# A change to a kernel

A Trainium2 kernel in raw Bass. Each change is traced through the code before it is run; then its result is given, and at the end why.

## The inputs

From the reference program:

~~~python
D_MODEL = 1024
BATCH = 1
SEQ = 512
DEPTH = 2
CTX_LEN = 256
GRID_W = 64
POOL_WINDOWS = (2, 4, 8, 16)
POOL_GROUPS = len(POOL_WINDOWS)
POOL_GROUP_DIM = D_MODEL // 8
POOL_DIM = POOL_GROUPS * POOL_GROUP_DIM
MLA_HEADS = 8
QK_NOPE = 64
QK_ROPE = 32
V_DIM = 64
Q_LORA = D_MODEL // 4
KV_LORA = D_MODEL // 8
QK_DIM = QK_NOPE + QK_ROPE
KV_OFF = POOL_DIM + Q_LORA
MIX_IN = POOL_DIM + Q_LORA + KV_LORA + QK_ROPE
MIX_OUT = POOL_DIM + MLA_HEADS * V_DIM
ROPE_THETA = 10000.0
Q_BLOCK = 128
CONV_WIDTH = 31
N_EXPERTS = 16
EXPERT_FF = D_MODEL
CAPACITY_FACTOR = 2
EPS = 1e-6
N_EVEN = (DEPTH + 1) // 2
N_ODD = DEPTH // 2
kernel_name = "hybrid_pool_mla_conformer_ecmoe_dit"
_drawn_inputs = setup_inputs
def setup_inputs(seed: int = 0) -> dict:
    key = jax.random.key(seed)
    ks = jax.random.split(key, 32)
    nrm = lambda k, shape, s: jax.random.normal(k, shape, jnp.float32) * s
    D, L = D_MODEL, DEPTH
    return {
        "x": nrm(ks[0], (BATCH, SEQ, D), 1.0),
        "c": nrm(ks[1], (BATCH, D), 1.0),
        "ctx": nrm(ks[2], (BATCH, CTX_LEN, D), 1.0),
        "c_ctx": nrm(ks[3], (D,), 1.0),
        "ada_w": nrm(ks[4], (L, D, 6 * D), 0.5 * D ** -0.5),
        "ada_b": nrm(ks[5], (L, 6 * D), 0.02),
        "norm1_g": 1.0 + nrm(ks[6], (L, D), 0.02),
        "norm2_g": 1.0 + nrm(ks[7], (L, D), 0.02),
        "mix_w_in": nrm(ks[8], (N_EVEN, D, MIX_IN), D ** -0.5),
        "pool_w": nrm(ks[9], (N_EVEN, POOL_GROUPS, POOL_GROUP_DIM, POOL_GROUP_DIM), POOL_GROUP_DIM ** -0.5),
        "pool_scale": 1.0 + nrm(ks[10], (N_EVEN, POOL_DIM), 0.1),
        "q_norm_g": 1.0 + nrm(ks[11], (N_EVEN, Q_LORA), 0.02),
        "kv_norm_g": 1.0 + nrm(ks[12], (N_EVEN, KV_LORA), 0.02),
        "w_uq": nrm(ks[13], (N_EVEN, Q_LORA, MLA_HEADS * QK_DIM), Q_LORA ** -0.5),
        "w_ukv": nrm(ks[14], (N_EVEN, KV_LORA, MLA_HEADS * (QK_NOPE + V_DIM)), KV_LORA ** -0.5),
        "mix_w_out": nrm(ks[15], (N_EVEN, MIX_OUT, D), MIX_OUT ** -0.5),
        "conv_w_pw1": nrm(ks[16], (N_ODD, D, 2 * D), D ** -0.5),
        "conv_b_pw1": nrm(ks[17], (N_ODD, 2 * D), 0.02),
        "conv_w_dw": nrm(ks[18], (N_ODD, CONV_WIDTH, D), CONV_WIDTH ** -0.5),
        "conv_b_dw": nrm(ks[19], (N_ODD, D), 0.02),
        "conv_ln_g": 1.0 + nrm(ks[20], (N_ODD, D), 0.02),
        "conv_ln_b": nrm(ks[21], (N_ODD, D), 0.02),
        "conv_w_pw2": nrm(ks[22], (N_ODD, D, D), D ** -0.5),
        "conv_b_pw2": nrm(ks[23], (N_ODD, D), 0.02),
        "router_w": nrm(ks[24], (L, D, N_EXPERTS), D ** -0.5),
        "exp_wg": nrm(ks[25], (L, N_EXPERTS, D, EXPERT_FF), D ** -0.5),
        "exp_wu": nrm(ks[26], (L, N_EXPERTS, D, EXPERT_FF), D ** -0.5),
        "exp_wd": nrm(ks[27], (L, N_EXPERTS, EXPERT_FF, D), EXPERT_FF ** -0.5),
        "final_g": 1.0 + nrm(ks[28], (D,), 0.02),
    }
def setup_inputs(seed=0):
    import zlib
    import numpy as np
    out = dict(_drawn_inputs(seed))
    spreads = {}
    factors = {'ctx': 6.266,
     'c_ctx': 2.984,
     'norm1_g': 8.0,
     'norm2_g': 6.322,
     'q_norm_g': 8.0,
     'kv_norm_g': 8.0,
     'conv_b_pw1': 28.027,
     'conv_b_dw': 26.583,
     'conv_ln_g': 37.239,
     'conv_ln_b': 53.746,
     'conv_b_pw2': 28.82,
     'final_g': 7.479}
    for name, (base, spread) in spreads.items():
        noise = np.random.default_rng([zlib.crc32(name.encode()), seed]).standard_normal(out[name].shape)
        drawn = base * np.exp(spread * noise) if base else spread * noise
        out[name] = __import__('jax').numpy.asarray(drawn.astype(out[name].dtype))
    for name, factor in factors.items():
        out[name] = (out[name] * factor).astype(out[name].dtype)
    return out
~~~

## The kernel

This version passes the check below. Parts that the changes do not touch are left out, as marked.

~~~python
import concourse.bass as bass
from concourse import mybir
from contextlib import ExitStack
D = 1024
N = 512
NCTX = 256
T = N // 128
CT = NCTX // 128
KT = T + CT
K8 = D // 128
HEADS = 8
NOPE = 64
# ... lines 13 to 21 left out
CONVW = 31
HALO = CONVW // 2
EXPERTS = 16
PAIRS = EXPERTS // 2
CAP = 2 * N // EXPERTS
SCALE = float(QK) ** -0.5
EPS = 1e-6
SLOTS = 6
# ... lines 30 to 38 stand in the diff
    o += [("cT", (k,), "VS"[k % 2]) for k in range(K8 // 2)]
    o += [("xT", (k,), "VS"[k % 2]) for k in range(K8)]
    o += [("zlat", (4,), "V"), ("zlat", (5,), "V"), ("zlat", (0,), "V"), ("latT", (4,), "S"),
          ("zpool", (0,), "S"), ("latT", (5,), "S"), ("zlat", (1,), "V"), ("latT", (0,), "S"),
          ("zpool", (1,), "S"), ("zlat", (2,), "V"), ("latT", (1,), "S"), ("zpool", (2,), "S"),
          ("zlat", (3,), "V"), ("latT", (2,), "S"), ("zpool", (3,), "S"), ("latT", (3,), "S")]
# ... lines 45 to 54 stand in the diff
        o += [(kind, (t, 0), "V")]
        if t:
            o += [("hT", (t - 1, 0), "V"), ("hT", (t - 1, 1), "S")]
# ... lines 58 to 88 stand in the diff
PLACES = {(n >= IN_L1, kind, args): n for n, (kind, args, _) in enumerate(ITEMS)}
def place(layer, kind, *args):
# ... lines 91 to 126 stand in the diff
    def __call__(self, ins):
        self.n += 1
        ins.then_inc(self.sem, 1)
        self.eng.wait_ge(self.sem, self.n)
def build(nc, x_in, c_in, ctx_in, cctx_in, ada_w, ada_b, norm1_g, norm2_g, mix_w_in, pool_w, pool_scale,
# ... lines 132 to 138 left out
    with stack:
        def sb(name, shape):
            return stack.enter_context(nc.sbuf_tensor(name, shape, fp32))
        def sem(name):
            return stack.enter_context(nc.semaphore(name))
# ... lines 144 to 146 left out
        hT = sb("hT", [128, K8, N])
        consts = sb("consts", [128, 128 + 64 + 2])
        ident, iota, pick = consts[:, 0:128], consts[:, 128:192], consts[:, 192:194]
        ones = sb("ones", [128, 128])
# ... lines 151 to 153 left out
        cond = sb("cond", [128, K8, 32])
# ... lines 155 to 159 left out
        g1_row = sb("g1_row", [128, D])
        g2_row = sb("g2_row", [128, D])
        dwT = sb("dwT", [128, K8, CONVW])
# ... lines 163 to 172 left out
        ARENA = 11450
        arena = sb("arena", [128, ARENA])
# ... lines 175 to 189 left out
        cut = carver(0)
# ... lines 191 to 208 left out
        exps = cut(2, KT * 128)
        exps_flat = exps.rearrange("p a b -> p (a b)")
# ... lines 211 to 217 stand in the diff
        pT = hT_flat[:, 4 * N:4 * N + 2 * KT * 128].rearrange("p (a b) -> p a b", a=2)
        diffT = hT_flat[:, 4 * N:6 * N].rearrange("p (a b) -> p a b", a=2)
# ... lines 220 to 222 left out
        cut = carver(0)
# ... lines 224 to 232 left out
        cut = carver(ROUTE)
        aff = cut(T, EXPERTS)
        shifted = cut(T, EXPERTS)
        slot_of = cut(T, EXPERTS)
        aff_cols = cut(3, T)
        top8 = cut(8)
        cut = carver(0)
# ... lines 240 to 246 stand in the diff
        tap_diag = cut(2, PE_TAPS, 128)
        sig = cut(2, N)
        ln_sq = cut(2, N)
        odd_taps = cut(2, N)
        shift = cut(N)
# ... lines 252 to 259 stand in the diff
        slot_in = [sem(f"slot_in{q}") for q in range(SLOTS)]
        moe_used = sem("moe_used")
        ones_set, cond_ready, filled, drained_v, drained_s = map(
            sem, ("ones_set", "cond_ready", "filled", "drained_v", "drained_s"))
        drained = {"V": drained_v, "S": drained_s}
        v_chain, s_chain, p_chain = sem("v_chain"), sem("s_chain"), sem("p_chain")
        ssq_ready, rstd_ready, xn_ready, x_updated = map(sem, ("ssq_ready", "rstd_ready", "xn_ready", "x_updated"))
        cols_ready, diag_ready = sem("cols_ready"), sem("diag_ready")
# ... lines 268 to 270 left out
        max_step, scores_ready, bias_ready, exp_done, pT_ready, pT_drained, o_ready, recip_done, o_done = map(
            sem, ("max_step", "scores_ready", "bias_ready", "exp_done", "pT_ready", "pT_drained", "o_ready", "recip_done",
                  "o_done"))
        aff_exp_done, aff_ready, slots_ready = map(
            sem, ("aff_exp_done", "aff_ready", "slots_ready"))
        onehot_built, xs_filled, xs_drained_v, xs_drained_s, gT_filled, gT_drained = map(
            sem, ("onehot_built", "xs_filled", "xs_drained_v", "xs_drained_s", "gT_filled", "gT_drained"))
# ... lines 278 to 284 stand in the diff
            sem, ("ln_root_done", "scaled", "swish_done", "bias_in", "bias_added"))
        final_in, out_ready, out_done = sem("final_in"), sem("out_ready"), sem("out_done")
        block = stack.enter_context(nc.Block())
        NORM = {("n1", 0): 0, "ctx": 4, ("n2", 0): 6, ("n1", 1): 10, ("n2", 1): 14, "final": 18}
        def column(v):
            return v.rearrange("(p k) -> p k", k=K8)
        def slot(g):
            return ring[:, g % SLOTS, :]
        @block.sync
        def _(sp):
            sp.dma_start(cond_raw[:, 0, :], column(c_in[0, :])).then_inc(cond_in, 16)
            sp.dma_start(cond_raw[:, 1, :], column(cctx_in)).then_inc(cond_in, 16)
            sp.dma_start(consts[:, :], small_tab).then_inc(consts_in, 16)
            sp.dma_start(x[:, :, :], x_in[0, :, :].rearrange("(t p) d -> p t d", p=128)).then_inc(x_arrived, 16)
# ... lines 299 to 309 stand in the diff
                assert len(parts) == 1 + (g in TWO_DMAS)
                if g >= SLOTS:
                    slot_free(g)
# ... lines 313 to 319 stand in the diff
            at = 0
            for v in (b_pw1[0, :], b_dw[0, :], ln_g[0, :], ln_b[0, :], pool_scale[0, :], q_norm_g[0, :], kv_norm_g[0, :]):
                n = v.shape[0] // 128
                sp.dma_start(vec_rows[at:at + n, :], v.rearrange("(c p) -> c p", p=128)).then_inc(params_in, 16)
# ... lines 324 to 338 left out
            sp.dma_start(rope_q, rope_tab[:, 0:N]).then_inc(attn_w_in, 16)
            sp.dma_start(rope_k.rearrange("p a t r -> p (a t r)"), rope_tab[:, N:N + 2 * T * ROPE])\
              .then_inc(attn_w_in, 16)
            sp.dma_start(uq, w_uq[0, :, :].rearrange("(k p) n -> p k n", p=128)).then_inc(attn_w_in, 16)
            sp.dma_start(ukv, w_ukv[0, :, :]).then_inc(attn_w_in, 16)
# ... lines 344 to 358 stand in the diff
                    w = (exp_wg, exp_wu, exp_wd)[q // 4]
                    src = w[l, :, :, :].rearrange("(g e) (p k) n -> g p e (k n)", e=2, k=K8)
# ... lines 361 to 363 left out
                    else:
                        sp.wait_ge(moe_used, j * 12 + (MOE_GRANULES * l + q - SLOTS + 1))
                    sp.dma_start(ring[:, s, :].rearrange("p (e n) -> p e n", e=2),
                                 src[j, :, :, 2 * D * (q % 4):2 * D * (q % 4 + 1)]).then_inc(slot_in[s], 16)
# ... lines 368 to 370 left out
            for q in range(4):
                g = G_PW1 + q
# ... lines 373 to 382 stand in the diff
            for t in range(T):
                sp.wait_ge(out_ready, t + 1)
                sp.dma_start(out[0, t * 128:(t + 1) * 128, :], xn[:, t, :]).then_inc(out_done, 16)
            sp.wait_ge(out_done, 16 * T)
        @block.tensor
        def _(pe):
# ... lines 389 to 392 left out
            def drained_through(n, engines="VS"):
                for e in engines:
                    if drains(e, n):
                        pe.wait_ge(drained[e], drains(e, n))
# ... lines 397 to 408 left out
            def moments(c):
                pe.wait_ge(centred, c + 1)
                nc.tensor.matmul(PS[:, 6, :], one_dth[:, :], conv[:, c, :], start=c == 0, stop=c == K8 - 1)
                pe.wait_ge(sq_ready, c + 1)
                last = nc.tensor.matmul(PS[:, 7, :], one_dth[:, :], ln_sq[:, c % 2, :], start=c == 0, stop=c == K8 - 1)
                if c < K8 - 1:
                    last.then_inc(moments_added, 1)
                return last
            def fill(n):
# ... lines 418 to 420 left out
                if n >= NB and n not in (len(L0), IN_L1):
                    e = ITEMS[n - NB][2]
                    pe.wait_ge(drained[e], drains(e, n - NB))
                B = PS[:, bank, :]
                if kind == "params":
                    pe.wait_ge(consts_in, 16)
                    pe.wait_ge(params_in, 16 * 8)
                    for c in range(K8):
# ... lines 429 to 447 stand in the diff
                        for t in range(T):
# ... lines 449 to 463 left out
                elif kind == "latT":
                    t = args[0]
                    pe.wait_ge(drained_v, drains("V", place(0, "zlat", t)))
                    row = lat[:, LAT_ORDER.index(t) % 2, :]
# ... lines 468 to 489 left out
                elif kind == "value":
                    kt = args[0]
                    drained_through(place(0, "latT", 3), "S")
                    pe.wait_ge(attn_w_in, 16 * 4)
                    w = ukv.rearrange("p (h e) -> p h e", h=HEADS)[:, :, NOPE:NOPE + VD]
                    last = nc.tensor.matmul(B, kvT[:, kt * 128:(kt + 1) * 128], w, start=True, stop=True)
# ... lines 496 to 502 stand in the diff
                    pe.wait_ge(o_done, UNITS)
                    for t in range(T):
                        last = transpose(B[:, t * 128:(t + 1) * 128], o_heads[:, t, args[0] * 128:(args[0] + 1) * 128])
                elif kind == "mix":
                    t, half = args
                    drained_through(place(0, "oT", 3))
                    wait_granule(G_MIXOUT)
# ... lines 510 to 513 left out
                elif kind in ("hT", "h1T"):
                    t, half = args
# ... lines 516 to 534 left out
                elif kind in ("pwg", "pwa"):
# ... lines 536 to 540 left out
                    for k in range(K8):
                        last = nc.tensor.matmul(B, w[:, k, int(kind == "pwg"), (c % 2) * 128:(c % 2) * 128 + 128],
                                                hT[:, k, :], start=k == 0, stop=k == K8 - 1)
# ... lines 544 to 556 stand in the diff
                elif kind == "moments":
                    moments(K8 - 2)
                    last = moments(K8 - 1)
                elif kind == "pw2":
                    t, half = args
                    wait_granule(G_PW2)
# ... lines 563 to 572 left out
            S = [PS[:, 2 * b:2 * b + 2, :].rearrange("p a b -> p (a b)") for b in range(2)]
# ... lines 574 to 702 left out
        def _(act_e):
            sc = nc.scalar
            chain = Chain(act_e, s_chain)
            def square(m, source, junk):
                sc.activation(junk, source, ACT.Square, accum_out=ssq[:, m:m + 1]).then_inc(ssq_ready, 1)
            def drain(n):
# ... lines 709 to 726 left out
                    return
# ... lines 728 to 733 stand in the diff
                if kind == "logit":
                    t = args[0]
                    act_e.wait_ge(drained_v, drains("V", n))
# ... lines 737 to 744 stand in the diff
                    sc.activation(ln_sq[:, c % 2, :], conv[:, c, :], ACT.Square).then_inc(sq_ready, 1)
                if kind == "moments":
                    act_e.wait_ge(drained_v, drains("V", n))
                    sc.activation(ln_rstd, ln_rstd, ACT.Sqrt).then_inc(ln_root_done, 1)
                    for t in range(T):
                        act_e.wait_ge(scaled, t + 1)
# ... lines 751 to 786 left out
                elif kind == "row":
                    s, half = args
                    row = (g1_row if s == 2 else g2_row)[:, :].rearrange("p (n k) -> p k n", k=K8)
# ... lines 790 to 792 left out
                elif kind in ("hT", "h1T"):
# ... lines 794 to 800 stand in the diff
                                             ACT.Identity, bias=cols[:, l, 3 * norm, 0, k:k + 1],
                                             scale=amp[:, l, norm, 0, k:k + 1])
                elif kind == "affT":
                    last = sc.activation(affT[0:EXPERTS, :], B[0:EXPERTS, :], ACT.Copy)
                elif kind == "pwg":
                    c = args[0]
                    if c >= 2:
# ... lines 808 to 813 stand in the diff
                              ACT.Silu).then_inc(cond_ready, 1)
            act_e.wait_ge(x_arrived, 16)
            for t in range(T):
                square(t, x[:, t, :], xn[:, t, :])
            act_e.wait_ge(ctx_arrived, 16)
# ... lines 819 to 822 left out
            S = [PS[:, 2 * b:2 * b + 2, :].rearrange("p a b -> p (a b)") for b in range(2)]
# ... lines 824 to 872 left out
            def mixture(l):
# ... lines 874 to 876 left out
                pair(l, PAIRS - 1, False)
            mixture(0)
# ... lines 879 to 885 stand in the diff
            act_e.dma_start(g1_row[:, :], final_g.unsqueeze(0).to_broadcast([128, D])).then_inc(final_in, 16)
            mixture(1)
            for t in range(T):
                act_e.wait_ge(scat_added, 16 * PAIRS - 8 + 2 * t + 2)
                square(NORM["final"] + t, x[:, t, :], xn[:, t, :])
        @block.vector
# ... lines 892 to 898 stand in the diff
            def amplitude(l, norm, samples=1):
                for i in range(samples):
                    last = v.scalar_tensor_tensor(amp[:, l, norm, i, :], cols[:, l, 3 * norm + 1, i, :], 1.0,
                                                  ng[:, l, norm, :], ALU.add, ALU.mult)
                return last
            def section(l, s, bank_ap):
# ... lines 905 to 911 stand in the diff
                tmp = ada_rows[:, half, :]
                v.tensor_tensor(tmp, B, g1_row[:, half * N:(half + 1) * N], ALU.mult).then_inc(drained_v, 1)
                dve.wait_ge(drained_v, drains("V", place(l, "pw2" if l else "mix", t, half)))
                if l:
# ... lines 916 to 936 stand in the diff
                for r in range(CAP // 8):
                    chain(v.max(top8[0:EXPERTS, :], src))
# ... lines 939 to 946 left out
            def drain(n):
# ... lines 948 to 961 left out
                elif kind == "sel":
# ... lines 963 to 965 left out
                    if s in (1, 4):
                        chain(section(0, s, B[:, 0:16]))
                        amplitude(0, s // 3, 2).then_inc(drained_v, 1)
                    else:
                        section(0, s, B[:, 0:16]).then_inc(drained_v, 1)
                    dve.wait_ge(drained_v, drains("V", n))
# ... lines 972 to 979 stand in the diff
                        k = 2 * args[0] + j if i else args[0]
                        dst, src = (hcT[:, k, :], B[:, j * NCTX:(j + 1) * NCTX]) if i else (hT[:, k, :], B)
                        last = v.tensor_scalar(dst, src, amp[:, 0, 0, i, k:k + 1], cols[:, 0, 0, i, k:k + 1],
                                               ALU.mult, ALU.add)
                elif kind == "zlat":
                    t = args[0]
                    seq = LAT_ORDER.index(t)
                    row = lat[:, seq % 2, :]
# ... lines 988 to 1012 left out
                elif kind == "band":
                    if args[0] >= 2:
                        dve.wait_ge(filled, place(0, "poolw", args[0] - 2) + 1)
                    last = v.tensor_copy(diffT[:, args[0] % 2, :], B)
                elif kind == "value":
                    last = v.tensor_copy(values[:, args[0], :], B)
# ... lines 1019 to 1029 stand in the diff
                    t, half = args
# ... lines 1031 to 1038 stand in the diff
                    norm = int(kind == "hT")
                    for i in range(4):
# ... lines 1041 to 1044 left out
                elif kind == "logit":
                    t = args[0]
                    chain(v.reduce_max(aff_cols[:, 0, t:t + 1], B[:, 0:EXPERTS], AX.X))
                    v.tensor_scalar(shifted[:, t, :], B[:, 0:EXPERTS], aff_cols[:, 0, t:t + 1], None, ALU.subtract)\
                     .then_inc(drained_v, 1)
# ... lines 1050 to 1052 left out
                    chain(v.reciprocal(aff_cols[:, 2, t:t + 1], aff_cols[:, 1, t:t + 1]))
                    v.tensor_scalar(aff[:, t, :], shifted[:, t, :], aff_cols[:, 2, t:t + 1], None, ALU.mult)\
# ... lines 1055 to 1061 stand in the diff
                    if c == 0:
                        dve.wait_ge(halo_set, 4)
                    if c >= 2:
                        dve.wait_ge(filled, place(1, "taps", c - 2) + 1)
                    v.scalar_tensor_tensor(u_pad[:, c % 2, HALO:HALO + N], B, a_bias[:, c:c + 1], sig[:, c % 2, :],
                                           ALU.add, ALU.mult).then_inc(drained_v, 1)
# ... lines 1068 to 1074 stand in the diff
                        if j == 0:
                            ins = v.tensor_scalar(to, u, dwT[:, c, 0:1], dw_bias[:, c:c + 1], ALU.mult, ALU.add)
# ... lines 1077 to 1095 stand in the diff
                    chain(v.tensor_copy(ln_mean, PS[:, 6, :]))
                    chain(v.tensor_tensor(shift, ln_mean, ln_mean, ALU.mult))
                    v.scalar_tensor_tensor(ln_rstd, PS[:, 7, :], EPS, shift, ALU.add, ALU.subtract)\
                     .then_inc(drained_v, 1)
# ... lines 1100 to 1118 left out
            S = [PS[:, 2 * b:2 * b + 2, :].rearrange("p a b -> p (a b)") for b in range(2)]
# ... lines 1120 to 1194 left out
            def mixture(l):
# ... lines 1196 to 1198 left out
                with dve.Fori(0, PAIRS - 1, 1) as j:
                    pair(l, j, True)
# ... lines 1201 to 1210 stand in the diff
                drain(n)
            dve.wait_ge(drained_v, drains("V", len(ITEMS) - 1))
# ... lines 1213 to 1220 left out
        def _(pool):
            p = nc.gpsimd
            chain = Chain(pool, p_chain)
# ... lines 1224 to 1254 left out
            for t in range(T):
                reciprocal_root(NORM[("n1", 1)] + t)
# ... lines 1257 to 1286 stand in the diff
                reciprocal_root(NORM["final"] + t)
_INS = ["x", "c", "ctx", "c_ctx", "ada_w", "ada_b", "norm1_g", "norm2_g", "mix_w_in", "pool_w", "pool_scale",
        "q_norm_g", "kv_norm_g", "w_uq", "w_ukv", "mix_w_out", "conv_w_pw1", "conv_b_pw1", "conv_w_dw", "conv_b_dw",
        "conv_ln_g", "conv_ln_b", "conv_w_pw2", "conv_b_pw2", "router_w", "exp_wg", "exp_wu", "exp_wd", "final_g"]
def tables():
# ... lines 1292 to 1309 left out
    band = np.zeros((128, 4, 5, 128), np.float32)
# ... lines 1311 to 1325 left out
    arrays, args = {}, []
# ... lines 1327 to 1333 left out
~~~

## The check

Each version is built for the chip and then run in the instruction-level simulator with its race detector on. The run must end, and the outputs must be finite and agree with the reference within bounds. A version can fail by a data race, a semaphore race, a deadlock, NaN or inf, wrong values, a read of memory that it has not written, or a refusal by the build. The simulator fills memory that was never written with NaN and refuses most reads of bytes that still belong to an earlier tile. The race detector takes semaphore waits and drains, with what follows from them, as order. Queue order serves between TensorE's matmuls and transposes, except in the row-tile case below; on another engine it does not order a compute instruction's write after an earlier compute instruction's read, whatever the distance. It also counts as data races, when nothing orders them, two engines on one PSUM bank and 32-partition quadrant, reads included; two matmuls from different row tiles of one tiling mode into one bank and quadrant; and two Pool instructions in which different Q7 cores both read or both write the same 16 partitions, the cores being counted from each operand's start partition. A wait on an engine's compute instruction covers its earlier compute instructions. Most reads of SBUF or PSUM bytes last written under another tensor's name are refused, padding included.

## Change 1, to the kernel above

~~~diff
--- before.py
+++ after.py
@@ -30,9 +30,12 @@
 SLOT_WORDS = 4096
 NB = 6
 VEC_ROWS = 5 * K8 + 4 + 2 + 1
-PE_TAPS = 5
+PE_TAPS = 4
+PE_TAPS_LAST = 14
 UNITS = HEADS * T
 LAT_ORDER = [4, 5, 0, 1, 2, 3]
+def conditioning(kind, s):
+    return [(kind, (2 * s,), "S"), (kind, (2 * s + 1,), "S"), ("sel" + kind[3:], (s,), "V")]
 def l0_items():
     o = [("params", (), "V"), ("ada", (0,), "S"), ("ada", (1,), "S"), ("sel", (0,), "V"),
          ("ada", (2,), "S"), ("ada", (3,), "S"), ("sel", (1,), "V")]
@@ -45,10 +48,9 @@
     o += [("band", (0,), "V"), ("band", (1,), "V"), ("poolw", (0,), "S"), ("poolw", (1,), "S"),
           ("band", (2,), "V"), ("band", (3,), "V"), ("poolw", (2,), "S"), ("poolw", (3,), "S")]
     o += [("value", (k,), "VS"[k % 2]) for k in range(KT)]
-    for s in range(2, 6):
-        o += [("ada", (2 * s,), "S"), ("ada", (2 * s + 1,), "S"), ("sel", (s,), "V")]
-    o += [("row", (2, 0), "S"), ("row", (2, 1), "V"), ("row", (5, 0), "S"), ("row", (5, 1), "V")]
-    return o
+    for s in range(2, 5):
+        o += conditioning("ada", s)
+    return o + [("row", (2, 0), "S"), ("row", (2, 1), "V")]
 def product_and_route(kind):
     o = []
     for t in range(T):
@@ -58,31 +60,28 @@
         o += [(kind, (t, 1), "V")]
         if t:
             o += [("logit", (t - 1,), "V")]
-        if kind == "mix" and t:
-            o += [("asum", (t - 1,), "V")]
-    o += [("hT", (T - 1, 0), "V"), ("hT", (T - 1, 1), "S"), ("logit", (T - 1,), "V")]
+    o += [("hT", (T - 1, 0), "V"), ("hT", (T - 1, 1), "S")]
     if kind == "mix":
-        o += [("asum", (T - 1,), "V")]
-    return o + [("affT", (), "S")]
+        o[-3:-3] = conditioning("ada", 5)
+        o += conditioning("ada1", 0)
+    o += [("logit", (T - 1,), "V"), ("affT", (), "S")]
+    o += conditioning("ada1", 1 if kind == "mix" else 5)
+    return o + [("slotT", (), "V"), ("row", (5, 0), "S"), ("row", (5, 1), "S")]
 def mix_items():
-    o = [("oT", (k,), "VS"[k % 2]) for k in range(4)] + product_and_route("mix")
-    for s in (4, 5):
-        o += [("ada1", (2 * s,), "S"), ("ada1", (2 * s + 1,), "S"), ("sel1", (s,), "V")]
-    return o + [("slotT", (), "V")]
+    return [("oT", (k,), "VS"[k % 2]) for k in range(4)] + product_and_route("mix")
 def conv_items():
     o = []
     for t in range(T):
         o += [("h1T", (t, 0), "V"), ("h1T", (t, 1), "S")]
-    o += [("row", (2, 0), "S"), ("row", (2, 1), "V"), ("row", (5, 0), "S"), ("row", (5, 1), "V")]
     for c in range(K8):
-        o += [("pwg", (c,), "S")]
+        o += [("pwg", (c,), "S"), ("pwa", (c,), "V")]
+        if c:
+            o += [("taps", (c - 1,), "V")]
         if c == 2:
             o += [("shift", (), "V")]
-        o += [("pwa", (c,), "V")]
-        if c:
-            o += [("taps", (c - 1,), "V")]
-    o += [("taps", (K8 - 1,), "V"), ("moments", (), "V")]
-    return o + product_and_route("pw2") + [("slotT", (), "V")]
+    o += [("taps", (K8 - 1,), "V")] + conditioning("ada1", 2) + [("row", (2, 0), "S"), ("row", (2, 1), "V")]
+    o += [("moments", (), "V")] + conditioning("ada1", 3) + conditioning("ada1", 4)
+    return o + product_and_route("pw2")
 L0, MIX, CONV = l0_items(), mix_items(), conv_items()
 ITEMS = L0 + MIX + CONV
 IN_L1 = len(L0) + len(MIX)
@@ -91,36 +90,32 @@
     return PLACES[(layer == 1, kind, args)]
 def drains(engine, through):
     return sum(e == engine for _, _, e in ITEMS[:through + 1])
-G_ADA = {b: b if b < 4 else b + 3 for b in range(12)}
-G_MIXIN = 4
-G_BAND = 6
-G_MIXOUT = 19
-G_ADA1 = {b: b + (15 if b < 4 else 17) for b in range(12)}
-G_MOE0 = 29
+ORDER = ([("ada", b) for b in range(4)] + [("mixin", 0), ("mixin", 1), ("band", 0)] + [("ada", b) for b in range(4, 10)]
+         + [("mixout", 0), ("mixout", 1), ("ada", 10), ("ada", 11)] + [("ada1", b) for b in range(4)]
+         + [("moe0", n) for n in range(12 * PAIRS)] + [("pw1", q) for q in range(4)]
+         + [("ada1", b) for b in range(4, 10)] + [("pw2", 0), ("pw2", 1), ("ada1", 10), ("ada1", 11)]
+         + [("moe1", n) for n in range(12 * PAIRS)])
+GRANULE = {name: g for g, name in enumerate(ORDER)}
+G_MIXIN, G_BAND, G_MIXOUT, G_PW1, G_PW2 = (GRANULE[(name, 0)] for name in ("mixin", "band", "mixout", "pw1", "pw2"))
+G_MOE = [GRANULE[("moe0", 0)], GRANULE[("moe1", 0)]]
 MOE_GRANULES = 12 * PAIRS
-G_PW1 = G_MOE0 + MOE_GRANULES
-G_PW2 = G_PW1 + 4
-G_MOE1 = G_PW2 + 2
-G_MOE = [G_MOE0, G_MOE1]
 TWO_DMAS = {G_BAND} | {G_PW1 + q for q in range(4)}
 def arrivals(g):
     return 16 * sum(1 + (n in TWO_DMAS) for n in range(g % SLOTS, g + 1, SLOTS))
 def last_use(g):
-    for b, n in G_ADA.items():
-        if n == g:
-            return place(0, "ada", b)
-    for b, n in G_ADA1.items():
-        if n == g:
-            return place(0, "ada1", b)
-    if g < G_BAND:
-        return place(0, "zpool", T - 1)
-    if g == G_BAND:
-        return place(0, "poolw", 3)
-    if g < G_MOE0:
-        return place(0, "mix", T - 1, 1)
-    if g < G_PW2:
-        return place(1, "pwa", 2 * (g - G_PW1) + 1)
-    return place(1, "pw2", T - 1, 1)
+    name, i = ORDER[g]
+    if name == "ada":
+        return place(0, "ada", i)
+    if name == "ada1":
+        return place(0 if i < 4 else 1, "ada1", i)
+    if name == "pw1":
+        return place(1, "pwa", 2 * i + 1)
+    return {"mixin": place(0, "zpool", T - 1), "band": place(0, "poolw", 3), "mixout": place(0, "mix", T - 1, 1),
+            "pw2": place(1, "pw2", T - 1, 1)}[name]
+def pe_taps(c):
+    return PE_TAPS_LAST if c == K8 - 1 else PE_TAPS
+def dve_steps(parity, c):
+    return sum((CONVW - pe_taps(i) + 1 - parity) // 2 for i in range(c))
 class Chain:
     def __init__(self, eng, sem):
         self.eng, self.sem, self.n = eng, sem, 0
@@ -211,7 +206,6 @@
         vec_rows = exps_flat[:, 1280:1408]
         lat_junk = exps_flat[:, 1024:1280]
         lat_junk2 = exps_flat[:, 1408:1536]
-        diag0 = exps_flat[:, 0:D].rearrange("p (k n) -> p k n", k=K8)
         catT = hT
         hT_flat = hT[:, :, :].rearrange("p a b -> p (a b)")
         xn_flat = xn[:, :, :].rearrange("p a b -> p (a b)")
@@ -240,7 +234,6 @@
         affT = cut(N)
         left = cut(N)
         running = cut(N)
-        ada_sums = arena[:, 2048:4096].rearrange("p (a b) -> p a b", a=2)
         cut = carver(0)
         u_pad = cut(2, N + 2 * HALO)
         conv = cut(K8, N)
@@ -252,8 +245,11 @@
         ln_mean = cut(N)
         ln_rstd = cut(N)
         assert ln_rstd.offset + N <= arena[:, ROUTE:].offset
-        diag1 = sig.rearrange("p a b -> p (a b)").rearrange("p (k n) -> p k n", k=K8)
-        bias_row = ln_sq.rearrange("p a b -> p (a b)")
+        bias_row = xn_flat[:, 2 * D:3 * D]
+        last_diag = xn_flat[:, 0:PE_TAPS_LAST * 128].rearrange("p (a b) -> p a b", a=PE_TAPS_LAST)
+        diags = {(0, 2): exps_flat[:, 0:D], (1, 2): xn_flat[:, 3 * D:4 * D], (0, 5): arena[:, 10000:10000 + D],
+                 (1, 5): arena[:, 10000:10000 + D]}
+        diags = {key: v.rearrange("p (k n) -> p k n", k=K8) for key, v in diags.items()}
         PS = stack.enter_context(nc.psum_tensor("PS", [128, 8, N], fp32))
         cond_in, x_arrived, ctx_arrived, consts_in, params_in, small_in, attn_w_in = map(
             sem, ("cond_in", "x_arrived", "ctx_arrived", "consts_in", "params_in", "small_in", "attn_w_in"))
@@ -278,7 +274,7 @@
         silu_done, act_done, aT_filled, aT_drained_v, aT_drained_s, y_done, scat_filled, scat_added = map(
             sem, ("silu_done", "act_done", "aT_filled", "aT_drained_v", "aT_drained_s", "y_done", "scat_filled",
                   "scat_added"))
-        ada1_summed, even_step, odd_step = map(sem, ("ada1_summed", "even_step", "odd_step"))
+        even_step, odd_step = sem("even_step"), sem("odd_step")
         halo_set, tap_diag_ready, conv_done, centred, sq_ready, moments_added = map(
             sem, ("halo_set", "tap_diag_ready", "conv_done", "centred", "sq_ready", "moments_added"))
         ln_root_done, scaled, swish_done, bias_in, bias_added = map(
@@ -299,11 +295,8 @@
             sp.dma_start(ctx_x, ctx_in[0, :, :].rearrange("(t p) d -> p t d", p=128)).then_inc(ctx_arrived, 16)
             def slot_free(g):
                 before = g - SLOTS
-                summed = [b for b in range(8) if G_ADA1[b] == before]
-                if summed:
-                    sp.wait_ge(ada1_summed, summed[0] + 1)
-                elif G_MOE0 <= before < G_PW1:
-                    sp.wait_ge(moe_used, before - G_MOE0 + 1)
+                if ORDER[before][0] == "moe0":
+                    sp.wait_ge(moe_used, ORDER[before][1] + 1)
                 else:
                     sp.wait_ge(filled, last_use(before) + 1)
             def load(g, parts):
@@ -313,7 +306,7 @@
                 for dst, src in parts:
                     sp.dma_start(dst, src).then_inc(slot_in[g % SLOTS], 16)
             def load_ada(l, b):
-                g = (G_ADA1 if l else G_ADA)[b]
+                g = GRANULE[("ada1" if l else "ada", b)]
                 load(g, [(slot(g).rearrange("p (k n) -> p k n", k=K8),
                           ada_w[l, :, b * N:(b + 1) * N].rearrange("(p k) n -> p k n", k=K8))])
             sp.dma_start(dw_rows[0:CONVW, :], w_dw[0, :, :]).then_inc(params_in, 16)
@@ -344,15 +337,15 @@
             load(G_BAND, [(slot(G_BAND)[:, 0:20 * 128], band_tab),
                           (slot(G_BAND)[:, 20 * 128:24 * 128].rearrange("p (g n) -> p g n", g=4),
                            pool_w[0, :, :, :].rearrange("g p n -> p g n"))])
-            for b in range(4, 12):
+            for b in range(4, 10):
                 load_ada(0, b)
-            for b in range(4):
-                load_ada(1, b)
             for h in range(2):
                 g = G_MIXOUT + h
                 load(g, [(slot(g).rearrange("p (k n) -> p k n", k=4),
                           mix_w_out[0, h * N:(h + 1) * N, :].rearrange("(k p) n -> p k n", p=128))])
-            for b in range(4, 12):
+            for b in (10, 11):
+                load_ada(0, b)
+            for b in range(4):
                 load_ada(1, b)
             def load_pair(l, j):
                 for q in range(12):
@@ -373,10 +366,14 @@
                 dst = slot(g).rearrange("p (k h c) -> p k h c", k=K8, h=2)
                 src = pw1[0, :, :].rearrange("(p k) (h q c) -> p k h q c", k=K8, h=2, q=4)
                 load(g, [(dst[:, :, h, :], src[:, :, h, q, :]) for h in range(2)])
+            for b in range(4, 10):
+                load_ada(1, b)
             for h in range(2):
                 g = G_PW2 + h
                 load(g, [(slot(g).rearrange("p (k n) -> p k n", k=4),
                           pw2[0, h * N:(h + 1) * N, :].rearrange("(k p) n -> p k n", p=128))])
+            for b in (10, 11):
+                load_ada(1, b)
             load_pair(1, 0)
             with sp.Fori(1, PAIRS, 1) as j:
                 load_pair(1, j)
@@ -429,19 +426,14 @@
                         transpose(B[:, c * CONVW:(c + 1) * CONVW], dw_rows[0:CONVW, c * 128:(c + 1) * 128], CONVW)
                     last = transpose(B[:, 256:256 + VEC_ROWS], vec_rows[0:VEC_ROWS, :], VEC_ROWS)
                 elif kind in ("ada", "ada1"):
-                    g = (G_ADA if kind == "ada" else G_ADA1)[args[0]]
+                    g = GRANULE[(kind, args[0])]
                     pe.wait_ge(cond_ready, 2)
                     wait_granule(g)
                     w = slot(g).rearrange("p (k n) -> p k n", k=K8)
                     last = ada_block(w, bank)
                 elif kind in ("sel", "sel1"):
-                    drained_through(place(0, "ada" if kind == "sel" else "ada1", 2 * args[0] + 1), "S")
+                    drained_through(n - 1, "S")
                     last = ada_select(bank)
-                elif kind == "asum":
-                    pe.wait_ge(ada1_summed, 2 * args[0] + 2)
-                    for k in range(K8):
-                        last = nc.tensor.matmul(B[:, 2 * k:2 * k + 2], ada_sums[:, args[0] % 2, k::K8], ones[:, 0:2],
-                                                start=True, stop=True)
                 elif kind in ("xT", "cT"):
                     pe.wait_ge(xn_ready, 6)
                     if kind == "xT":
@@ -496,7 +488,7 @@
                 elif kind == "row":
                     s, half = args
                     pe.wait_ge(diag_ready, 2 * l + (1 if s == 2 else 2))
-                    diag = diag1 if l else diag0
+                    diag = diags[(int(l), s)]
                     last = nc.tensor.matmul(B, ones[:, :], diag[:, 4 * half:4 * half + 4, :].rearrange("p a b -> p (a b)"),
                                             start=True, stop=True)
                 elif kind == "oT":
@@ -544,13 +536,14 @@
                 elif kind == "taps":
                     c = args[0]
                     pe.wait_ge(drained_v, drains("V", place(1, "pwa", c)))
-                    pe.wait_ge(tap_diag_ready, c + 1)
-                    if c >= 2:
-                        moments(c - 2)
-                    for i in range(PE_TAPS):
-                        j = CONVW - PE_TAPS + i
-                        last = nc.tensor.matmul(B, tap_diag[:, c % 2, i, :], u_pad[:, c % 2, j:j + N],
-                                                start=i == 0, stop=i == PE_TAPS - 1)
+                    pe.wait_ge(tap_diag_ready, c + 2 if c < K8 - 1 else 1)
+                    for b in {3: (0, 1)}.get(c, (c - 2,) if c > 3 else ()):
+                        moments(b)
+                    many = pe_taps(c)
+                    for i in range(many):
+                        j = CONVW - many + i
+                        w = last_diag[:, i, :] if c == K8 - 1 else tap_diag[:, c % 2, i, :]
+                        last = nc.tensor.matmul(B, w, u_pad[:, c % 2, j:j + N], start=i == 0, stop=i == many - 1)
                 elif kind == "shift":
                     pe.wait_ge(conv_done, 1)
                     last = nc.tensor.matmul(B, ones[:, :], conv[:, 0, :], start=True, stop=True)
@@ -728,6 +721,8 @@
                 if kind in ("mix", "pw2") and args[1] == 1:
                     t = args[0]
                     act_e.wait_ge(x_updated, 8 * l + 2 * t + 2)
+                    if l and t == 2:
+                        act_e.wait_ge(bias_added, T)
                     m = NORM[("n2", l)] + t
                     square(m, x[:, t, :], xn[:, t, :])
                     return
@@ -737,8 +732,12 @@
                     sc.activation(shifted[:, t, :], shifted[:, t, :], ACT.Exp, accum_out=aff_cols[:, 1, t:t + 1])\
                       .then_inc(aff_exp_done, 1)
                     return
-                if kind == "taps" and args[0] or kind == "moments":
-                    c = args[0] - 1 if kind == "taps" else K8 - 1
+                ready = ()
+                if kind == "moments":
+                    ready = (K8 - 1,)
+                elif kind == "taps" and args[0] >= 2:
+                    ready = (0, 1) if args[0] == 2 else (args[0] - 1,)
+                for c in ready:
                     act_e.wait_ge(centred, c + 1)
                     if c >= 2:
                         act_e.wait_ge(moments_added, c - 1)
@@ -794,7 +793,7 @@
                     t, half = args
                     norm = int(kind == "hT")
                     if l:
-                        act_e.wait_ge(cols_ready, 1)
+                        act_e.wait_ge(cols_ready, 1 + norm)
                     for i in range(4):
                         k = 4 * half + i
                         last = sc.activation(hT[:, k, t * 128:(t + 1) * 128], B[:, i * 128:(i + 1) * 128],
@@ -808,6 +807,8 @@
                         act_e.wait_ge(drained_v, drains("V", place(1, "pwa", c - 2)))
                     last = sc.activation(sig[:, c % 2, :], B, ACT.Sigmoid, bias=g_bias[:, c:c + 1])
                 last.then_inc(drained_s, 1)
+                if (kind, args) == ("pwg", (0,)):
+                    act_e.dma_start(bias_row, b_pw2[0, :].unsqueeze(0).to_broadcast([128, D])).then_inc(bias_in, 16)
             act_e.wait_ge(cond_in, 32)
             for v in range(2):
                 sc.activation(cond[:, :, 16 * v:16 * v + 16], cond_raw[:, v, :].unsqueeze(2).to_broadcast([128, K8, 16]),
@@ -879,7 +880,6 @@
             for t in range(T):
                 act_e.wait_ge(scat_added, 8 * PAIRS - 8 + 2 * t + 2)
                 square(NORM[("n1", 1)] + t, x[:, t, :], xn[:, t, :])
-            act_e.dma_start(bias_row, b_pw2[0, :].unsqueeze(0).to_broadcast([128, D])).then_inc(bias_in, 16)
             for n in range(IN_L1, len(ITEMS)):
                 drain(n)
             act_e.wait_ge(x_updated, 16)
@@ -892,7 +892,6 @@
         def _(dve):
             v = nc.vector
             chain = Chain(dve, v_chain)
-            STEPS = ((CONVW - PE_TAPS + 1) // 2, (CONVW - PE_TAPS) // 2)
             def normalise(m, dst, src):
                 dve.wait_ge(rstd_ready, m + 1)
                 v.tensor_scalar(dst, src, rstd[:, m:m + 1], None, ALU.mult).then_inc(xn_ready, 1)
@@ -905,7 +904,7 @@
                 return v.tensor_tensor(cols[:, l, s, :, :], bank_ap.rearrange("p (k v) -> p v k", v=2),
                                        ada_bias[:, l, s, :].unsqueeze(1).to_broadcast([128, 2, K8]), ALU.add)
             def make_diag(l, s):
-                v.tensor_tensor(diag1 if l else diag0, ident.unsqueeze(1).to_broadcast([128, K8, 128]),
+                v.tensor_tensor(diags[(l, s)], ident.unsqueeze(1).to_broadcast([128, K8, 128]),
                                 cols[:, l, s, 0, :].unsqueeze(2).to_broadcast([128, K8, 128]), ALU.mult)\
                  .then_inc(diag_ready, 1)
             def residual(l, t, half, B):
@@ -916,21 +915,6 @@
                     dve.wait_ge(bias_added, t + 1)
                 v.tensor_tensor(x[:, t, half * N:(half + 1) * N], x[:, t, half * N:(half + 1) * N], tmp, ALU.add)\
                  .then_inc(x_updated, 1)
-            def sum_ada(b):
-                g = G_ADA1[b]
-                dve.wait_ge(slot_in[g % SLOTS], arrivals(g))
-                if b >= 4:
-                    dve.wait_ge(filled, place(0, "asum", b // 2 - 2) + 1)
-                acc = ada_sums[:, (b // 2) % 2, (b % 2) * N:(b % 2 + 1) * N]
-                w = slot(g).rearrange("p (k n) -> p k n", k=K8)
-                for k in range(K8):
-                    if k == 0:
-                        ins = v.tensor_scalar(acc, w[:, 0, :], cond[:, 0, 0:1], None, ALU.mult)
-                    else:
-                        ins = v.scalar_tensor_tensor(acc, w[:, k, :], cond[:, k, 0:1], acc, ALU.mult, ALU.add)
-                    if k < K8 - 1:
-                        chain(ins)
-                ins.then_inc(ada1_summed, 1)
             def choose(l):
                 dve.wait_ge(drained_s, drains("S", place(l, "affT")))
                 src = affT[0:EXPERTS, :]
@@ -972,8 +956,16 @@
                     if s == 2:
                         make_diag(0, 2)
                     return
-                elif kind in ("asum", "sel1"):
-                    last = section(1, args[0], B[:, 0:16])
+                elif kind == "sel1":
+                    s = args[0]
+                    section(1, s, B[:, 0:16]).then_inc(drained_v, 1)
+                    dve.wait_ge(drained_v, drains("V", n))
+                    if s == 2:
+                        make_diag(1, 2)
+                    if s == 4:
+                        amplitude(1, 1).then_inc(cols_ready, 1)
+                        dve.wait_ge(cols_ready, 2)
+                    return
                 elif kind in ("xT", "cT"):
                     i = int(kind == "cT")
                     for j in range(1 + i):
@@ -1019,11 +1011,7 @@
                 elif kind == "row":
                     s, half = args
                     row = (g1_row if s == 2 else g2_row)[:, :].rearrange("p (n k) -> p k n", k=K8)
-                    v.tensor_copy(row[:, 4 * half:4 * half + 4, :], B.rearrange("p (k n) -> p k n", k=4))\
-                     .then_inc(drained_v, 1)
-                    if s == 2:
-                        make_diag(l, 5)
-                    return
+                    last = v.tensor_copy(row[:, 4 * half:4 * half + 4, :], B.rearrange("p (k n) -> p k n", k=4))
                 elif kind == "oT":
                     last = v.tensor_copy(catT[:, 4 + args[0], :], B)
                 elif kind in ("mix", "pw2"):
@@ -1031,8 +1019,6 @@
                     residual(l, t, half, B)
                     if half and t == 0:
                         normalise(NORM[("n2", l)], xn[:, 0, :], x[:, 0, :])
-                    if l == 0:
-                        sum_ada(2 * t + half)
                     return
                 elif kind in ("hT", "h1T"):
                     t, half = args
@@ -1055,7 +1041,9 @@
                      .then_inc(aff_ready, 1)
                     return
                 elif kind == "slotT":
-                    last = v.tensor_copy(slot_of.rearrange("p a b -> p (a b)"), B[:, 0:T * EXPERTS])
+                    v.tensor_copy(slot_of.rearrange("p a b -> p (a b)"), B[:, 0:T * EXPERTS]).then_inc(drained_v, 1)
+                    make_diag(l, 5)
+                    return
                 elif kind == "pwa":
                     c = args[0]
                     dve.wait_ge(drained_s, drains("S", place(1, "pwg", c)))
@@ -1068,7 +1056,7 @@
                     dve.wait_ge(drained_v, drains("V", n))
                     if c > 1:
                         dve.wait_ge(conv_done, c - 1)
-                    for j in range(CONVW - PE_TAPS):
+                    for j in range(CONVW - pe_taps(c)):
                         to = (conv[:, c, :], odd_taps[:, c % 2, :])[j % 2]
                         step = (even_step, odd_step)[j % 2]
                         u = u_pad[:, c % 2, j:j + N]
@@ -1077,19 +1065,14 @@
                         elif j == 1:
                             ins = v.tensor_scalar(to, u, dwT[:, c, 1:2], None, ALU.mult)
                         else:
-                            dve.wait_ge(step, c * STEPS[j % 2] + j // 2)
+                            dve.wait_ge(step, dve_steps(j % 2, c) + j // 2)
                             ins = v.scalar_tensor_tensor(to, u, dwT[:, c, j:j + 1], to, ALU.mult, ALU.add)
                         ins.then_inc(step, 1)
                     return
                 elif kind == "taps":
                     c = args[0]
-                    dve.wait_ge(odd_step, (c + 1) * STEPS[1])
-                    v.tensor_tensor(odd_taps[:, c % 2, :], odd_taps[:, c % 2, :], B, ALU.add).then_inc(drained_v, 1)
-                    dve.wait_ge(drained_v, drains("V", n))
-                    dve.wait_ge(even_step, (c + 1) * STEPS[0])
-                    v.tensor_tensor(conv[:, c, :], conv[:, c, :], odd_taps[:, c % 2, :], ALU.add)\
-                     .then_inc(conv_done, 1)
-                    return
+                    dve.wait_ge(odd_step, dve_steps(1, c + 1))
+                    last = v.tensor_tensor(odd_taps[:, c % 2, :], odd_taps[:, c % 2, :], B, ALU.add)
                 elif kind == "shift":
                     last = v.tensor_scalar(shift, B, 1.0 / 128, None, ALU.mult)
                 elif kind == "moments":
@@ -1201,10 +1184,8 @@
                 pair(l, PAIRS - 1, False)
             dve.wait_ge(drained_v, drains("V", IN_L1 - 1))
             mixture(0)
-            amplitude(1, 0)
-            amplitude(1, 1).then_inc(cols_ready, 1)
+            amplitude(1, 0).then_inc(cols_ready, 1)
             dve.wait_ge(cols_ready, 1)
-            make_diag(1, 2)
             for t in range(T):
                 normalise(NORM[("n1", 1)] + t, xn[:, t, :], x[:, t, :])
             for n in range(IN_L1, len(ITEMS)):
@@ -1257,30 +1238,42 @@
             for b in range(2):
                 for a in (0, HALO + N):
                     p.memset(u_pad[:, b, a:a + HALO], 0.0).then_inc(halo_set, 1)
-            pool.wait_ge(filled, place(1, "row", 5, 1) + 1)
+            pool.wait_ge(filled, place(1, "h1T", T - 1, 1) + 1)
+            def whole(c):
+                pool.wait_ge(drained_v, drains("V", place(1, "taps", c)))
+                pool.wait_ge(even_step, dve_steps(0, c + 1))
+                p.tensor_tensor(conv[:, c, :], conv[:, c, :], odd_taps[:, c % 2, :], ALU.add).then_inc(conv_done, 1)
+                pool.wait_ge(conv_done, c + 1)
             def centre(c):
                 pool.wait_ge(drained_v, drains("V", place(1, "shift")))
-                pool.wait_ge(conv_done, c + 1)
                 p.tensor_tensor(conv[:, c, :], conv[:, c, :], shift, ALU.subtract).then_inc(centred, 1)
-            for c in range(K8):
-                if c >= 2:
+            for c in [K8 - 1] + list(range(K8 - 1)):
+                many = pe_taps(c)
+                if 2 <= c < K8 - 1:
                     pool.wait_ge(filled, place(1, "taps", c - 2) + 1)
-                for i in range(PE_TAPS):
-                    j = CONVW - PE_TAPS + i
-                    last = p.tensor_scalar(tap_diag[:, c % 2, i, :], ident, dwT[:, c, j:j + 1], None, ALU.mult)
+                for i in range(many):
+                    j = CONVW - many + i
+                    w = last_diag[:, i, :] if c == K8 - 1 else tap_diag[:, c % 2, i, :]
+                    last = p.tensor_scalar(w, ident, dwT[:, c, j:j + 1], None, ALU.mult)
                 last.then_inc(tap_diag_ready, 1)
-                if c >= 3:
-                    centre(c - 3)
-                if c == 1:
-                    pool.wait_ge(bias_in, 16)
-                    pool.wait_ge(drained_s, drains("S", place(1, "row", 2, 0)))
-                    pool.wait_ge(drained_v, drains("V", place(1, "row", 2, 1)))
-                    chain(p.tensor_tensor(bias_row, bias_row, g1_row[:, :], ALU.mult))
-                    pool.wait_ge(xn_ready, NORM[("n1", 1)] + T)
-                    for t in range(T):
-                        p.tensor_tensor(x[:, t, :], x[:, t, :], bias_row, ALU.add).then_inc(bias_added, 1)
-            for c in range(K8 - 3, K8):
-                centre(c)
+                if 2 <= c < K8 - 1:
+                    whole(c - 2)
+                if c == 3:
+                    centre(0)
+                if 3 <= c < K8 - 1:
+                    centre(c - 2)
+            whole(K8 - 3)
+            centre(K8 - 3)
+            whole(K8 - 2)
+            centre(K8 - 2)
+            whole(K8 - 1)
+            centre(K8 - 1)
+            pool.wait_ge(bias_in, 16)
+            pool.wait_ge(drained_s, drains("S", place(1, "row", 2, 0)))
+            pool.wait_ge(drained_v, drains("V", place(1, "row", 2, 1)))
+            chain(p.tensor_tensor(bias_row, bias_row, g1_row[:, :], ALU.mult))
+            for t in range(T):
+                p.tensor_tensor(x[:, t, :], x[:, t, :], bias_row, ALU.add).then_inc(bias_added, 1)
             for t in range(T):
                 reciprocal_root(NORM[("n2", 1)] + t)
             for t in range(T):
~~~

### Trace

**Step 1. The hunks.**
- Constants: `PE_TAPS` 5→4, `PE_TAPS_LAST = 14`, `conditioning`.
- Items: section 5 of layer 0 moves into MIX, and sections 0, 1 of layer 1 become `ada1` and `sel1` items there. Sections 2 to 5 of layer 1 go into CONV. `asum` goes, `row (5,*)` ends each route, and `pwa` precedes `taps`.
- `ORDER`/`GRANULE` replace the G tables; `last_use`, `pe_taps`, `dve_steps` are new.
- Buffers: `bias_row` to xn tile 2, `last_diag` to xn words 0 to 1791, `diags` to exps, xn tile 3 and arena 10000 to 11023.
- SP: load order. PE: `sel`, `row`, `taps`. ACT: the `bias_added` wait, the squares, `cols_ready`, the bias DMA.
- DVE: `sum_ada` removed, `sel1`, `slotT` makes diag 5, `taps` does only the odd add. Pool: `whole`, `centre`, the bias at the end.

**Step 2. Ring.** ORDER numbers: ada 0-3 at 0-3, mixin 4-5, band 6, ada 4-9 at 7-12, mixout 13-14, ada 10-11 at 15-16, ada1 0-3 at 17-20, moe0 21-116, pw1 117-120, ada1 4-9 at 121-126, pw2 127-128, ada1 10-11 at 129-130, moe1 from 131. SP loads in that order. Can a load need a slot whose last use follows its own consumer?
- g=12 (ada 9) needs band's `poolw 3`, which is earlier.
- g=15 needs ada 6.
- g=19 (ada1 2) needs `mix (3,1)`; its consumer comes after `affT`.
- g=123 (ada1 6) needs `pwa 1`.
- g=127 (pw2) needs ada1 4, consumed before `moments`.
- g=129 needs ada1 6.
- g=131 needs ada1 8.

Each points backwards in ITEMS. `place(0 if i < 4 else 1, "ada1", i)` matches the lists. The MoE slot arithmetic is partly left out; the shown wait uses q, j and l.

**Step 3. Insertion.** `o[-3:-3] = conditioning("ada", 5)` lands when the tail is mix(3,1), logit(2), hT(3,0), hT(3,1), hence right after mix(3,1). The triple stays contiguous, so `drained_through(n - 1, "S")` covers both halves.

**Step 4. ada_rows.** `residual` uses `ada_rows[:, half, :]` as scratch, and ada drains on ACT presumably fill the same buffer (those lines are left out). Could ada 10 overwrite a residual? At mix(3,1) ACT waits `x_updated` ≥ 8·0+6+2 = 8, which follows the last read of tmp. In layer 1 the count is 16 at pw2(3,1), before ada1 10. In the other direction, DVE's pw2(0,0) follows `filled`, which PE raises after sel1(4)'s select. Both directions are held.

**Step 5. Diagonal count.** The sequence is sel(2)→1, slotT→2, sel1(2)→3, slotT→4. PE waits `2 * l + (1 if s == 2 else 2)`: 1, 2, 3, 4. cols for section 5 exist by then: sel(5) precedes layer 0's slotT, and sel1(5) precedes layer 1's.

**Step 6. Arena 10000.** The conv carve totals 1084+4096+1024+1024+1024+1024+512·3 = 10812. The old total, with five taps, was 11068, and its assert puts ROUTE at 11068 or above. The diagonal ends at 11024, so aff and slot_of are clear. It covers parts of ln_mean and ln_rstd, whose users finish before pw2 is filled. In layer 0 it is written after slotT is filled. Whether the mixture's first DVE or Pool writes reach 10000 while PE reads row 5 depends on left-out carve lines; this stays open.

**Step 7. cols_ready.** amplitude(1,0) raises 1 after mixture 0; its section 1 came from MIX. sel1(4) raises 2. ACT waits `1 + norm`: 1 for h1T, 2 for hT. DVE waits 2 itself. sel1 waits its own `drained_v` before make_diag or amplitude reads cols, so the same-engine read-after-write, which the Trainium skill (VectorE: DVE Perf Modes) says DRAIN does not protect, has its semaphore.

**Step 8. Steps of the convolution.** With 4 taps on PE there are 27 on DVE: 14 even, 13 odd. `(31-4+1-0)//2` = 14 and `(31-4+1-1)//2` = 13. For c=7: 17 steps, 9 and 8; the formula gives 18//2 = 9, 17//2 = 8. The wait before step j asks for j//2 earlier ones. PE covers j = 27..30, or 17..30 for c=7, so all 31 taps are covered once.

**Step 9. Pool order.** The sequence is 7, 0, 1, ..., 6; `tap_diag_ready` is 1 for 7 and c+2 otherwise, as PE waits.
- First trips: c=2 waits for taps(0) filled, builds, then whole(0) waits taps(0)'s drain, giving conv_done 1. DVE order is pwa0, pwa1, taps0, pwa2; pwa2 wants conv_done 1, available without pwa2. Then taps1, and shift wants conv_done 1.
- c=3: whole(1), centre(0) and centre(1) after shift; pwa3 wants 2.
- Middle, c=5: whole(3) follows taps(3)'s drain; pwa5 wants 4.
- Last: pwa7 wants 6, from whole(5) after the loop, whose taps(5) drains before pwa7.

No cycle.

**Step 10. Moments.** ACT at taps(2) squares 0 and 1 with centred 2 from Pool's c=3. PE's taps(3) adds both. ACT at taps(3) squares 2, needing moments_added 1. PE's taps(4) adds 2. At taps(7) PE adds 5, giving 6; ACT at `moments` squares 7 needing exactly 6. Square 6, at taps(7), wants 5, which taps(6) gave. The ln_sq halves are therefore protected and nothing blocks.

**Step 11. conv and odd_taps.** Is Pool's `whole` ordered? It waits `drained_v` at taps(c) and `even_step` at dve_steps(0, c+1), both finishing counts, and then its own conv_done before centring. DVE reuses odd_taps[c%2] only after conv_done c-1. shift reads conv[0] before centre(0), held by the wait on shift's drain.

**Step 12. xn reuse.** last_diag is written after h1T(3,1) is filled, when PE has read all of xn. The bias DMA follows pwg(0)'s fill, later still. Diagonal (1,2) is tile 3, written after sel1(2)'s fill. For the overwrites by squares: tiles 0 and 1 need taps(7) read, tile 3 needs row(2,1) read, and PE has done both before pw2. Tile 2 is read by Pool, and the line `if l and t == 2: act_e.wait_ge(bias_added, T)` covers it.

**Step 13. x and g1_row.** The old Pool wait on xn_ready vanished. The bias add now follows centre(7), whose chain runs through h1T's fill and so xn_ready. residual waits `bias_added` t+1. The final_g DMA into g1_row follows x_updated 16, itself after Pool's product.

**Step 14. g2_row.** Both halves are now drained by ACT, ahead of its mixture work, and the increment of any later ACT compute instruction covers them. The halves expression on ACT and PE's wait before the mixture banks are left out; `half` is at least unpacked there.

**Step 15. Weighing.** No fault follows from the printed lines. The riskiest new access is ACT's square over xn tile 2 against Pool's bias_row reads, closed by the `bias_added, T` wait. The open remainder is the layer 0 diagonal at arena 10000 against early mixture writes; if it failed, it would be as a data race. The forecast is a pass.

Verdict before the run: it passes the check (chance of passing: 74 in 100).

### Result

The version passed the check.

## Why change 1 passed

A near version deadlocked:

~~~text
DeadlockException: Deadlock detected!
simulate(): machine quiescent with 17 timeline(s) still parked — deadlock:
  core 0 I-2068: parked on SemWait { wait: SyncWait { sync_type: semaphore, id: 118, ant_name: Some("drained_s"), wait_mode: sem_ge_imm, wait_value: Some(50), wait_reg: None }, receive_overhead_ns: 12 }
  core 0 I-226: parked on SemWait { wait: SyncWait { sync_type: semaphore, id: 116, ant_name: Some("filled"), wait_mode: sem_ge_imm, wait_value: Some(109), wait_reg: None }, receive_overhead_ns: 0 }
[cut]
~~~

From that version to this one:

~~~diff
--- before.py
+++ after.py
@@ -537,5 +537,5 @@
                     c = args[0]
                     pe.wait_ge(drained_v, drains("V", place(1, "pwa", c)))
-                    pe.wait_ge(tap_diag_ready, c + 1)
+                    pe.wait_ge(tap_diag_ready, c + 2 if c < K8 - 1 else 1)
                     for b in {3: (0, 1)}.get(c, (c - 2,) if c > 3 else ()):
                         moments(b)
@@ -722,4 +722,6 @@
                     t = args[0]
                     act_e.wait_ge(x_updated, 8 * l + 2 * t + 2)
+                    if l and t == 2:
+                        act_e.wait_ge(bias_added, T)
                     m = NORM[("n2", l)] + t
                     square(m, x[:, t, :], xn[:, t, :])
@@ -731,7 +733,9 @@
                       .then_inc(aff_exp_done, 1)
                     return
-                ready = {("taps", 2): (0, 1), "moments": (K8 - 1,)}.get(kind if kind == "moments" else (kind, *args), ())
-                if kind == "taps" and args[0] > 2:
-                    ready = (args[0] - 1,)
+                ready = ()
+                if kind == "moments":
+                    ready = (K8 - 1,)
+                elif kind == "taps" and args[0] >= 2:
+                    ready = (0, 1) if args[0] == 2 else (args[0] - 1,)
                 for c in ready:
                     act_e.wait_ge(centred, c + 1)
@@ -804,4 +808,6 @@
                     last = sc.activation(sig[:, c % 2, :], B, ACT.Sigmoid, bias=g_bias[:, c:c + 1])
                 last.then_inc(drained_s, 1)
+                if (kind, args) == ("pwg", (0,)):
+                    act_e.dma_start(bias_row, b_pw2[0, :].unsqueeze(0).to_broadcast([128, D])).then_inc(bias_in, 16)
             act_e.wait_ge(cond_in, 32)
             for v in range(2):
@@ -875,6 +881,4 @@
                 act_e.wait_ge(scat_added, 8 * PAIRS - 8 + 2 * t + 2)
                 square(NORM[("n1", 1)] + t, x[:, t, :], xn[:, t, :])
-            act_e.wait_ge(filled, place(1, "h1T", T - 1, 1) + 1)
-            act_e.dma_start(bias_row, b_pw2[0, :].unsqueeze(0).to_broadcast([128, D])).then_inc(bias_in, 16)
             for n in range(IN_L1, len(ITEMS)):
                 drain(n)
~~~

The fragile point is loading `bias_row`, now in `xn_flat[:, 2 * D:3 * D]`. The tile may be overwritten only after PE's h1T transposes have read it, yet ACT must keep draining while PE fills. PE enforces the window with `if n >= NB and n not in (len(L0), IN_L1)`, so it stays at most six items ahead. The passing version issues the DMA inside `drain`, behind `if (kind, args) == ("pwg", (0,))`. pwg(0) comes after all eight h1T items, so the reads are over and ACT has emptied its h1T banks.

The near version instead made ACT wait for `place(1, "h1T", T - 1, 1) + 1` before draining any layer 1 item. With L0 at 60 items and MIX at 37, `IN_L1` is 97 and h1T(3,1) is item 104. PE must see item 98, h1T(0,1), drained by ACT before filling it. Forty-nine S items precede layer 1, so PE needs `drained_s` 50, the value in the message. ACT would give it only after `filled` reached 105.

The `filled` 109 wait is likely SP's: granule 123 reuses 117's slot, last used by pwa(1), item 108. ACT's own wait is not in the printed part. The deciding rule comes from the code: a wait on a fill must not precede a drain that fill needs.

On a chip. No chip run of this version is shown, and a pass in the simulator leaves that open.

The trace in hindsight. The forecast was right. Step 12 decided it in part: it placed the bias DMA after pwg(0)'s fill and closed the tile 2 overwrite with `bias_added, T`. It never tested that placement against the `NB` window, which the near run broke. Step 6 is false in "covers parts of ln_mean and ln_rstd": words 10000 to 11023 cover part of `ln_mean` (9788 to 10299) and all of `ln_rstd` (10300 to 10811). Step 1 is false in calling `last_use` new: the function stood before the change, which rewrote its body. Step 6's open doubt about early mixture writes at arena 10000 is settled by the result for the simulator only. Steps 2, 4, 6 and 14 rested partly on left-out lines.

To carry over. When a buffer's load is moved and guarded by a fill count, check that the waiting engine does not still owe a drain that this fill needs through the bank window (here `NB` items back). Compute both item numbers.
